# A change to a kernel

A Trainium2 kernel in raw Bass. Each change is traced through the code before it is run; then its result is given, and at the end why.

## The inputs

From the reference program:

~~~python
D_MODEL = 1024
BATCH = 1
SEQ = 512
DEPTH = 1
HEAD_DIM = 64
A_Q_HEADS = 8
A_KV_HEADS = 2
A_GROUP = A_Q_HEADS // A_KV_HEADS
B_GROUPS = ((128, 1), (512, 4), (2048, 16))
B_HEADS_PER_GROUP = 4
B_HEADS = B_HEADS_PER_GROUP * len(B_GROUPS)
GRID_W = 64
ROPE_THETA = 10000.0
Q_BLOCK = 128
N_EXPERTS = 16
EXPERT_FF = 1024
EC_CAPACITY_FACTOR = 2
NORM_EPS = 1e-6
NEG_INF = -1e30
A_Q_W = A_Q_HEADS * HEAD_DIM
A_KV_W = A_KV_HEADS * HEAD_DIM
B_W = B_HEADS * HEAD_DIM
B_OUT_W = B_HEADS_PER_GROUP * HEAD_DIM
N_IN = A_Q_W + 2 * A_KV_W + 3 * B_W + 2 * D_MODEL
kernel_name = "hybrid_gqa2drope_dilated_alibi_ecmoe"
_drawn_inputs = setup_inputs
def setup_inputs(seed: int = 0) -> dict:
    key = jax.random.key(seed)
    ks = jax.random.split(key, 16)
    f32 = jnp.float32
    nrm = lambda k, shape, fan_in: jax.random.normal(k, shape, f32) * (fan_in ** -0.5)
    gain = lambda k, shape: 1.0 + 0.02 * jax.random.normal(k, shape, f32)
    return {
        "x": jax.random.normal(ks[0], (BATCH, SEQ, D_MODEL), f32),
        "norm1_g": gain(ks[1], (DEPTH, D_MODEL)),
        "w_in": nrm(ks[2], (DEPTH, D_MODEL, N_IN), D_MODEL),
        "b_gates": 0.1 * jax.random.normal(ks[3], (DEPTH, 2 * D_MODEL), f32),
        "q_norm_g": gain(ks[4], (DEPTH, HEAD_DIM)),
        "k_norm_g": gain(ks[5], (DEPTH, HEAD_DIM)),
        "w_o_a": nrm(ks[6], (DEPTH, A_Q_W, D_MODEL), A_Q_W),
        "w_o_b": nrm(ks[7], (DEPTH, B_OUT_W, D_MODEL), B_OUT_W),
        "w_out": nrm(ks[8], (DEPTH, D_MODEL, D_MODEL), D_MODEL),
        "norm2_g": gain(ks[9], (DEPTH, D_MODEL)),
        "w_router": nrm(ks[10], (DEPTH, D_MODEL, N_EXPERTS), D_MODEL),
        "w_gate": nrm(ks[11], (DEPTH, N_EXPERTS, D_MODEL, EXPERT_FF), D_MODEL),
        "w_up": nrm(ks[12], (DEPTH, N_EXPERTS, D_MODEL, EXPERT_FF), D_MODEL),
        "w_down": nrm(ks[13], (DEPTH, N_EXPERTS, EXPERT_FF, D_MODEL), EXPERT_FF),
        "normf_g": gain(ks[14], (D_MODEL,)),
    }
def setup_inputs(seed=0):
    import zlib
    import numpy as np
    out = dict(_drawn_inputs(seed))
    spreads = {}
    factors = {'norm1_g': 7.175,
     'b_gates': 7.675,
     'q_norm_g': 8.0,
     'k_norm_g': 8.0,
     'norm2_g': 3.278,
     'normf_g': 2.876}
    for name, (base, spread) in spreads.items():
        noise = np.random.default_rng([zlib.crc32(name.encode()), seed]).standard_normal(out[name].shape)
        drawn = base * np.exp(spread * noise) if base else spread * noise
        out[name] = __import__('jax').numpy.asarray(drawn.astype(out[name].dtype))
    for name, factor in factors.items():
        out[name] = (out[name] * factor).astype(out[name].dtype)
    return out
~~~

## The kernel

This version passes the check below. Parts that the changes do not touch are left out, as marked.

~~~python
import math
from contextlib import ExitStack
import numpy as np
import concourse.bass as bass
from concourse import mybir
ALU = mybir.AluOpType
ACT = mybir.ActivationFunctionType
F32 = mybir.dt.float32
F32R = mybir.dt.float32r
AX = mybir.AxisListType.X
P = 128
SEQ = 512
D = 1024
NT = SEQ // P
KC = D // P
HD = 64
# ... lines 17 to 22 left out
NE = 16
FF = 1024
CAP = 2 * SEQ // NE
# ... lines 26 to 37 left out
RING = 4
SLOTS = 16
FIRST_PARTED, LAST_PARTED = range(8, 14), range(92, 96)
ONCE = (16, 7)
# ... lines 42 to 52 left out
def encoder_block(nc, x, norm1_g, w_in, b_gates, q_norm_g, k_norm_g, w_o_a, w_o_b, w_out, norm2_g,
# ... lines 54 to 64 left out
    def sb(name, shape, kib, dt=F32):
        return nc.alloc_sbuf_tensor_at(name, [P] + shape, dt, offset=base + int(kib * KIB))
# ... lines 67 to 76 left out
    W0 = 111.5
    x_in = sb("x_in", [NT, D], W0)
    g1_row = sb("g1_row", [D], W0 + 24)
    ones = sb("ones", [P], 76)
    rope_in = sb("rope_in", [2, NT, HD], W0 + 16)
    t1 = sb("t1", [A_HEADS + A_KV, HD], W0 + 16)
    t2 = sb("t2", [A_HEADS + A_KV, HD], W0 + 18.5)
    pT = sb("pT", [2, NT, SEQ], W0)
    probs_a = [sb(f"probs_a{i}", [SEQ], W0 + 16 + 2 * i) for i in range(3)]
    probs_b = [sb(f"probs_b{i}", [SEQ + 2 * P], W0 + at_) for i, at_ in enumerate((16, 19, 56))]
    vB = sb("vB", [NT, B_W], W0 + 22)
    vA = sb("vA", [NT, A_KV_W], W0 + 34)
    qA = sb("qA", [A_HEADS, SEQ], W0 + 36, F32R)
    kA = sb("kA", [A_KV, 2, SEQ], W0 + 52, F32R)
    dist = sb("dist", [NT, SEQ + 2 * P], W0 + 36)
    pT_dil = sb("pT_dil", [2, 2, SEQ], W0 + 48)
    q_parts = sb("q_parts", [2, A_HEADS, 2, HD], W0, F32R)
    k_parts = sb("k_parts", [2, A_KV, 3, HD], W0 + 8, F32R)
    squares = sb("squares", [D], W0 + 60)
    zA = sb("zA", [NT, A_HEADS + A_KV, HD], W0 + 60)
    qB = sb("qB", [NG, 2, SEQ], W0 + 60, F32R)
    kB = sb("kB", [2, NG, 2, SEQ], W0 + 72, F32R)
    qB_next = sb("qB_next", [2, SEQ], 105.5, F32R)
    stage_e = sb("stage_e", [2, SEQ], W0 + 60)
    m_a = sb("m_a", [SEQ], W0 + 48)
    m_b = sb("m_b", [SEQ], W0 + 50)
    mT_hi = sb("mT_hi", [KC, SEQ], W0 + 64, F32R)
    mT_lo = sb("mT_lo", [KC, SEQ], W0 + 80, F32R)
    x2 = sb("x2", [NT, D], 80)
    out_hi = sb("out_hi", [HALF_OUT, KC, P], W0, F32R)
    out_lo = sb("out_lo", [HALF_OUT, KC, P], W0 + 16, F32R)
    squares2 = sb("squares2", [D], 105.5)
# ... lines 109 to 114 left out
    slot_id = sb("slot_id", [CAP], 110)
    logit = sb("logit", [NT, NE], 110.25)
    w_rt = sb("w_rt", [KC, NE], 110.5)
    w_rt_wide = sb("w_rt_wide", [KC, 32], W0 + 28)
    four_parts = sb("four_parts", [2, P], W0 + 29)
    four_sum = sb("four_sum", [NE], W0 + 30)
    best = sb("best", [CAP], 101)
    left = sb("left", [2, SEQ // 2], 98)
    other = sb("other", [CAP], 100)
# ... lines 124 to 126 left out
    all_rows = sb("all_rows", [P], 102.5, F32R)
    same_row = sb("same_row", [2, NE, NT], 103)
    above = sb("above", [2, NE, NT], 105.5)
    within = sb("within", [2, NE, NT], 106, F32R)
    rank = sb("rank", [2, NE, NT], 106.5)
# ... lines 132 to 148 stand in the diff
    xin_next = sb("xin_next", [SEQ], 102)
    xin_of = (xin_next, act[:, 0, :])
    slot_aff = sb("slot_aff", [2, 2], 109.5)
    sum_hi = sb("sum_hi", [3, D], W0, F32R)
    sum_lo = sb("sum_lo", [3, D], W0 + 16, F32R)
    ident_r = sb("ident_r", [P], W0 + 12, F32R)
# ... lines 155 to 161 stand in the diff
    ssq, rstd = small[:, 32:36], small[:, 36:40]
    neg_half = small[:, 40:80]
    ssqA, rstdA = small[:, 80:120], small[:, 120:160]
    nmax, rsum, rinv = small[:, 160:164], small[:, 164:168], small[:, 168:172]
    smax, ssum, sinv = small[:, 172:176], small[:, 176:180], small[:, 180:184]
    ssq_half = small[:, 184:192]
    gq, gk = sb("gq", [HD], W0 + 70), sb("gk", [HD], W0 + 70.25)
    with ExitStack() as ctx:
# ... lines 170 to 172 left out
        bank = [psum[:, i, :] for i in range(8)]
# ... lines 174 to 227 left out
        w_slot_in = [sem(f"w_slot_in{i}") for i in range(SLOTS + len(ONCE))]
        w_slot_used = [sem(f"w_slot_used{i}") for i in range(SLOTS + len(ONCE))]
# ... lines 230 to 266 left out
        xin_done = sem("xin_done")
# ... lines 268 to 293 left out
        g_at = {g: n for n, g in enumerate(groups)}
        bank_of = [n % 4 for n, g in enumerate(groups) if g[0] == "tok"]
# ... lines 296 to 315 left out
        def tile_summed(eng, c, p=None):
            if p is None:
                p = 2 if c == NT - 1 else 1
# ... lines 319 to 327 stand in the diff
            if m in ONCE:
                return SLOTS + ONCE.index(m)
            return (m - sum(n < m for n in ONCE)) % SLOTS
        N_PARTS = 2 * len(HALVES) * PAIRS
        tenants = [[m for m in range(N_PARTS) if place_of(m) == i] for i in range(SLOTS + len(ONCE))]
        def turn_of(m):
            return tenants[place_of(m)].index(m)
        def wait_part_used(eng, m):
            eng.wait_ge(w_slot_used[place_of(m)], turn_of(m) + 1)
        def wait_place_free(eng, m):
# ... lines 338 to 346 stand in the diff
        A_LEAD = 3
        A_FILL = [min(N_COL_A * KC, A_LEAD + 2 + (i + 1) * (N_COL_A * KC - A_LEAD - 2) // (NA - 2)) for i in range(NA)]
        B_FILL = ([2, 3, 4, 5, 6, 8, 8, 8], [3, 6, 8, 8, 11, 14, 16, 16])
        def filled_at(plan, g):
            return next(i for i, steps in enumerate(plan) if steps >= KC * (g + 1))
# ... lines 352 to 362 left out
        def sum_of(c, f):
            return bank[SUM_BANKS[c] + f] if c in SUM_BANKS else x2[:, c, SEQ * f:SEQ * f + SEQ]
        def wait_sum(eng, c, f):
            if c in SUM_BANKS:
                eng.wait_ge(scattered, 8 * (PAIRS - 1) + LAST_PIECES.index((c, f)) + 1)
            else:
                eng.wait_ge(added, 8 * (PAIRS - 1) + f + 1)
# ... lines 370 to 393 left out
        def _(sp):
            def load_x(c):
                sp.dma_start(x_in[:, c, :], x_t[:, c, :]).then_inc(x_tile_in[c], 16)
            def load_strip(n):
                s = strips[n]
                if n >= RING:
                    wait_split(sp, n - RING)
                raw = w_raw[:, n % RING]
                done = w_raw_in[n % RING]
                if s[0] == "wo":
                    cols = slice(P * s[1], P * (s[1] + 1))
                    sp.dma_start(raw[:, 0:OA, :], w_oa_k[:, :, cols]).then_inc(done, 16)
                    sp.dma_start(raw[:, OA:OA + OB, :], w_ob_k[:, :, cols]).then_inc(done, 16)
                    return
                if s[0] == "out":
                    sp.dma_start(raw, w_out_k[:, :, P * s[1]:P * (s[1] + 1)]).then_inc(done, 16)
# ... lines 410 to 413 left out
                    col = COL_BK + (s[1] * B_HPG + 2 * s[2]) * HD
                else:
                    col = {"a": COL_A, "v": COL_BV, "ga": COL_GA, "gb": COL_GB}[s[0]] + P * s[1]
# ... lines 417 to 424 stand in the diff
                wait_place_free(sp, m)
                sp.dma_start(wslot[place][:, :, :].rearrange("p k n -> p (k n)"),
                             rows_of(m // 2)[:, n * (m % 2):n * (m % 2) + n]).then_inc(w_slot_in[place], 16)
            def load_half(half):
                if parted(half):
# ... lines 430 to 439 stand in the diff
                if n == 1:
                    for c in range(1, NT):
# ... lines 442 to 464 stand in the diff
                cols = slice(SEQ * f, SEQ * f + SEQ)
                if c == 0:
                    sp.wait_ge(fin_act_done, f + 1)
                else:
                    sp.wait_ge(fin_done, sum(t > 0 for t, _ in OUT_PIECES[:n + 1]))
                sp.dma_start(out_t[:, c, cols], fin[:, c, cols]).then_inc(out_written, 16)
            sp.wait_ge(out_written, 16 * 2 * NT)
        @block.gpsimd
        def _(pool):
# ... lines 474 to 480 left out
            def two_part_power(first_sum, second_sum, into, summed, n, begun, b, counted, done, first):
                pool.tensor_scalar(first_sum, first_sum, 1.0 / D, EPS, ALU.mult, ALU.add).then_inc(begun, 1)
                pool.wait_ge(begun, b)
                pool.wait_ge(summed, n)
                pool.tensor_scalar(into, second_sum, 1.0 / D, first_sum, ALU.mult, ALU.add).then_inc(counted, 1)
                pool.wait_ge(counted, first + 1)
                pool.tensor_tensor(into, into, neg_half[:, 0:1], ALU.pow).then_inc(done, 1)
            def rstd_of_x(c):
                pool.wait_ge(sumsq_done, c + 1)
                power(ssq[:, c:c + 1], rstd[:, c:c + 1], 1, D, ms_done, rstd_done, c)
# ... lines 491 to 496 left out
            for c in range(NT):
# ... lines 498 to 503 left out
                power(ssq[:, c:c + 1], rstd[:, c:c + 1], 1, D, ms_done, rstd2, NT + c)
# ... lines 505 to 509 left out
            for n, (c, h) in enumerate(LOW_BY_POOL):
# ... lines 511 to 516 left out
            for i, c in enumerate(LAST_TILES):
                pool.wait_ge(ssq3, 2 * i + 1)
                two_part_power(ssq_half[:, 2 * c:2 * c + 1], ssq_half[:, 2 * c + 1:2 * c + 2], rstd[:, c:c + 1],
                               ssq3, 2 * i + 2, ssq3_summed, i + 1, ms_done, rstd3, 2 * NT + i)
        @block.scalar
        def _(act_):
# ... lines 523 to 530 left out
            def high_hT(c):
                act_.wait_ge(x_turned, c + 1)
                act_.activation(hT_hi[:, :, P * c:P * c + P], turned_two[c % 2], ACT.Copy).then_inc(hT_hi_done, 1)
            def split_hi(n):
# ... lines 535 to 542 left out
                raw, hi, _ = parts_of(n)
                act_.activation(hi, raw, ACT.Copy).then_inc(w_hi_done, 1)
# ... lines 545 to 555 left out
            high_hT(2)
            split_hi(2)
            high_hT(3)
            split_hi(3)
# ... lines 560 to 566 stand in the diff
            def read_tok(kind, p, c):
                n = g_at[("tok", kind, p, c)]
                src = bank[bank_of[n]][:, 0:2 * P]
                act_.wait_ge(proj_done, n + 1)
                if kind == "v":
                    act_.activation(vB[:, c, 2 * P * p:2 * P * (p + 1)], src, ACT.Copy)\
                        .then_inc(proj_read_act, 1)
                elif p < 2:
                    act_.activation(zA[:, c, 4 * p:4 * p + 4, :], src.rearrange("p (h d) -> p h d", d=HD),
                                    ACT.Copy).then_inc(proj_read_act, 1)
                else:
                    act_.activation(zA[:, c, 8:10, :], src[:, 0:P].rearrange("p (h d) -> p h d", d=HD), ACT.Copy)
                    act_.activation(vA[:, c, :], src[:, P:2 * P], ACT.Copy).then_inc(proj_read_act, 1)
            def read_turned(c):
                for b in range(3):
# ... lines 582 to 585 left out
                    if b < 2:
                        act_.activation(qA[:, 4 * b:4 * b + 4, cols], src, ACT.Copy, scale=SCALE)\
                            .then_inc(a_turned_read, 1)
                    else:
                        dst = kA[:, :, :, cols].rearrange("p k v i -> p (k v) i")
                        act_.activation(dst, src, ACT.Copy).then_inc(a_turned_read, 1)
# ... lines 592 to 610 left out
            def read_probs(u):
                head, c = divmod(u, NT)
# ... lines 613 to 616 left out
                last = act_.activation(pT[:, head % 2, :, cols],
                                       tp[(0, 3)[u % 2]][:, :].rearrange("p (k i) -> p k i", i=P), ACT.Copy)
                if u >= NA:
                    last = act_.activation(pT_dil[:, head % 2, :, cols],
                                           tp[1][:, 0:2 * P].rearrange("p (g i) -> p g i", i=P), ACT.Copy)
                last.then_inc(pT_done, 1)
            def read_o(i):
                act_.wait_ge(pv_done, i + 1)
                act_.activation(oT_hi[:, i, :], tp[2][:, :], ACT.Copy).then_inc(o_hi_done, 1)
            def high_col(g, hh):
                _, kind, grp, hp = col_groups[g]
                act_.wait_ge(proj_done, N_TOK + g + 1)
                src = bank[bank_of[N_TOK + g]]
                half = slice(HD * hh, HD * hh + HD)
# ... lines 631 to 657 left out
            for hp in range(2):
# ... lines 659 to 665 left out
                for u in range(first, end + 2):
# ... lines 667 to 681 left out
                    for g in range(2) if hp else ():
                        if u == first + filled_at(B_FILL[1], g) + 2:
                            n = g_at[("gate", 0, g)]
                            act_.wait_ge(proj_done, n + 1)
                            act_.activation(stage_e[:, g, :], bank[bank_of[n]], ACT.Copy)\
# ... lines 687 to 694 left out
            for j in range(KC):
# ... lines 696 to 710 left out
                act_.activation(mT_hi[:, j, :], m_a[:, :], ACT.Copy).then_inc(m_hi_done, 1)
            for n in range(len(strips) - RING, len(strips)):
                split_hi(n)
            def square_x2(n, c, p, cols, into):
# ... lines 715 to 717 left out
                act_.activation(squares2[:, cols], x2[:, c, cols], ACT.Square, accum_out=into).then_inc(sumsq2, 1)
            def square_tile(c):
                square_x2(c, c, None, slice(0, D), ssq[:, c:c + 1])
            def square_most(c):
                square_x2(c, c, 1, slice(0, D - 2 * P), ssq[:, c:c + 1])
            def square_rest(c):
                square_x2(c + 1, c, None, slice(D - 2 * P, D), ssq_half[:, 0:1])
            def read_h2(c):
# ... lines 726 to 728 left out
                act_.activation(h2T[:, c % 2, 0:HALF, :],
                                tp[2 * (c % 2)][:, :].rearrange("p (k i) -> p k i", i=P), ACT.Copy)\
                    .then_inc(h2T_act_done, 1)
            def route_exp(c):
                act_.wait_ge(smax_done, c + 1)
                act_.activation(logit[:, c, :], logit[:, c, :], ACT.Exp,
                                accum_out=ssum[:, c:c + 1]).then_inc(sexp_done, 1)
# ... lines 736 to 742 stand in the diff
                act_.activation(four_parts[:, :, :].rearrange("p c i -> p (c i)"), bank[logit_bank[1]][:, P:3 * P],
                                ACT.Copy).then_inc(four_parts_read, 1)
            def read_two(c):
                read_four_parts()
            for step, c in ((square_tile, 0), (square_tile, 1), (read_h2, 0), (read_h2, 1), (high_xn, 0),
# ... lines 748 to 750 left out
                step(c)
            act_.wait_ge(proj_done, len(groups))
            for n, (c, h) in enumerate(LOW_BY_POOL):
                cols = slice(SEQ * h, SEQ * h + SEQ)
                if n == 0:
                    act_.wait_ge(sumsq2, NT + 1)
                    act_.wait_ge(logits_done, NT)
# ... lines 758 to 764 stand in the diff
            def high_sum(c):
                act_.wait_ge(added, 8 * (PAIRS - 2) + 2 * c + 2)
                act_.activation(sum_hi[:, SUM_TILES.index(c), :], x2[:, c, :], ACT.Copy).then_inc(sum_hi_done, 1)
            def read_first_xin(n):
                act_.wait_ge(gathered, n + 1)
                act_.activation(xin_next[:, 2 * P * n:2 * P * n + 2 * P], bank[6 + n][:, 0:2 * P], ACT.Copy)\
                    .then_inc(xin_read, 1)
            def read_xin(p, f):
                act_.wait_ge(gathered, xin_count(p, f))
                act_.wait_ge(xin_turned, xin_count(p, f) - 2)
                act_.activation(xin_of[f][:, :], bank[6 + f][:, :], ACT.Copy).then_inc(xin_read, 1)
            def sigmoid(i):
                wait_part_used(act_, part_at(i // 2, w_gate, 1, i % 2, HALF - 1))
# ... lines 778 to 780 left out
            def read_act(i):
                act_.wait_ge(act_turned, i + 1)
                act_.activation(actT[:, i % 2, :, :],
                                bank[2 * (i % 2)][:, :].rearrange("p (k i) -> p k i", i=P),
                                ACT.Copy).then_inc(actT_done, 1)
            def high_y(p, e):
                wait_part_used(act_, part_at(p, w_down, 1, e, HALF - 1))
                if p and e == 0:
                    act_.wait_ge(added, 8 * p)
                for f in range(2):
                    act_.activation(y_hi[CAP * e:CAP * e + CAP, SEQ * f:SEQ * f + SEQ],
                                    bank[4 + e][CAP * f:CAP * f + CAP, :], ACT.Copy).then_inc(y_hi_done, 1)
# ... lines 793 to 795 left out
            for p in range(PAIRS):
                if p == PAIRS - 1:
                    act_.wait_ge(give_turned, PAIRS)
                    act_.dma_start(gf[0:1, :], normf_g).then_inc(gf_in, 16)
                    act_.activation(ident_r[:, :], ident[:, :], ACT.Copy).then_inc(ident_r_done, 1)
# ... lines 801 to 803 left out
                    for f in range(2):
                        act_.activation(gf[:, SEQ * f:SEQ * f + SEQ], bank[2 + f][:, :], ACT.Copy).then_inc(gf_done, 1)
                sigmoid(2 * p)
                if p == PAIRS - 1:
# ... lines 808 to 812 left out
                if p + 1 < PAIRS:
# ... lines 814 to 827 left out
            for f in range(2):
                cols = slice(SEQ * f, SEQ * f + SEQ)
                act_.activation(fin[:, 0, cols], fin[:, 0, cols], ACT.Copy, scale=rstd[:, 0:1]).then_inc(fin_act_done, 1)
        @block.tensor
        def _(pe):
# ... lines 833 to 855 left out
            def res_steps(p, c, k0, k1, parts_done=None):
# ... lines 857 to 863 left out
                for k in range(k0, k1):
                    if parts_done is not None:
                        pe.wait_ge(parts_done, k + 1)
                    mm = split_product(bank[bank_of[n]][:, 0:width * P], k, KC, [t[:, k, cols] for t in (mT_hi, mT_lo)],
                                       [w[:, some, k, :] for w in parts])
                if k1 == KC:
                    mm.then_inc(proj_done, 1)
            def tok_steps(group, n0, act_parts, k0, k1):
# ... lines 872 to 878 left out
                for k in range(k0, k1):
                    mm = split_product(bank[bank_of[n]][:, 0:2 * P], k, KC, [t[:, k, cols] for t in act_parts],
                                       [w[:, s:s + 2, k, :] for w in (w_hi, w_lo)])
                if k1 == KC:
                    mm.then_inc(proj_done, 1)
            def tok_group(group, n0, act_parts):
                tok_steps(group, n0, act_parts, 0, KC)
            def col_steps(group, n0, k0, k1):
# ... lines 887 to 890 left out
                for k in range(k0, k1):
                    mm = split_product(bank[bank_of[n]], k, KC, [w[:, n0 % RING, k, :] for w in (w_hi, w_lo)],
                                       [t[:, k, :] for t in (hT_hi, hT_lo)])
                if k1 == KC:
                    mm.then_inc(proj_done, 1)
# ... lines 896 to 913 left out
            def first_group(c):
# ... lines 915 to 932 left out
                for k in range(KC):
                    mm = pe.matmul(into, hT_lo[:, k, cols], w_hi[:, s:s + 2, k, :], start=False, stop=(k == KC - 1))
                mm.then_inc(proj_done, 1)
# ... lines 936 to 939 left out
            for f in range(2):
                mm = pe.matmul(bank[2 + f][:, :], ones[0:1, :], g1_row[0:1, SEQ * f:SEQ * f + SEQ],
                               start=True, stop=True)
            mm.then_inc(g1_spread, 1)
# ... lines 944 to 962 left out
            def scores_a(u):
# ... lines 964 to 966 left out
                for v in range(2):
                    mm = pe.matmul(pp[u % 3][:, :], qA[:, h, P * c:P * c + P],
                                   kA[:, h // (A_HEADS // A_KV), v, :], start=(v == 0), stop=(v == 1))
                mm.then_inc(score_done, 1)
            def scores_b(u):
# ... lines 972 to 975 left out
                for g in range(NG):
                    dst = scores_two[u % 2][:, 0:SEQ] if g == 0 else \
                        scores_two[u % 2][:, SEQ + P * (g - 1):SEQ + P * g]
                    for v in range(2):
                        keys = kB[:, head % 2, g, v, :] if g == 0 else kB[:, head % 2, g, v, cols]
                        mm = pe.matmul(dst, q_of(head // 2, head % 2, g)[:, cols], keys, start=(v == 0), stop=(v == 1))
                mm.then_inc(score_done, 1)
# ... lines 983 to 995 left out
            def values_a(i):
# ... lines 997 to 1000 left out
                for k in range(NT):
                    for hh in range(2):
                        mm = pe.matmul(tp[2][HD * hh:HD * hh + HD, :], vA[:, k, HD * kv:HD * kv + HD],
                                       pT[:, hh, k, :], start=(k == 0), stop=(k == NT - 1))
                mm.then_inc(pv_done, 1)
            def values_b(hp):
# ... lines 1007 to 1013 left out
                for g in range(1, NG):
                    for c in range(NT):
                        for hh in range(2):
                            v0 = HD * (g * B_HPG + 2 * hp + hh)
                            cols = slice(P * c, P * c + P)
                            mm = pe.matmul(tp[2][HD * hh:HD * hh + HD, cols], vB[:, c, v0:v0 + HD],
                                           pT_dil[:, hh, g - 1, cols], start=False, stop=(g == NG - 1),
                                           skip_group_check=True)
                mm.then_inc(pv_done, 1)
# ... lines 1023 to 1074 left out
            for j in range(KC):
# ... lines 1076 to 1084 left out
                for b, (k0, k1) in enumerate(((0, OA), (OA, OA + OB))):
                    for k in range(k0, k1):
                        mm = split_product(tp[2 * (j % 2) + b][:, :], k - k0, k1 - k0,
                                           [w[:, n0 % RING, k, :] for w in (w_hi, w_lo)],
                                           [t[:, k, :] for t in (oT_hi, oT_lo)])
                    mm.then_inc(branch_done, 1)
# ... lines 1091 to 1099 left out
            def route(c, k0=0, k1=KC):
# ... lines 1101 to 1104 left out
                for k in range(k0, k1):
                    mm = pe.matmul(bank[logit_bank[c]][:, 0:NE], h2T[:, c % 2, k, :], w_rt[:, k, :],
                                   start=(k == 0), stop=(k == KC - 1))
                if k1 == KC:
                    mm.then_inc(logits_done, 1)
            def route_two():
# ... lines 1111 to 1113 left out
                for k in range(KC):
                    j = k % 4
                    mm = pe.matmul(bank[logit_bank[1]][32 * j:32 * j + 32, P:3 * P], w_rt_wide[:, k, :],
                                   h2T[:, 0:2, k, :], start=(k < 4), stop=(k >= 4))
                mm.then_inc(four_parts_done, 1)
# ... lines 1119 to 1171 left out
            def gather_slots(p, into):
# ... lines 1173 to 1177 left out
                for c in range(NT):
                    mm = pe.matmul(into[:, 0:4], pick[:, c, :, :], aff_parts[:, c, 2 * p:2 * p + 2, :],
                                   start=(c == 0), stop=(c == NT - 1))
                mm.then_inc(slots_gathered, 1)
            def gather_first(c, n):
                cols = slice(2 * P * n, 2 * P * n + 2 * P)
                for part in (xn_hi, xn_lo):
                    mm = pe.matmul(bank[6 + n][:, 0:2 * P], pick[:, c, :, :], part[:, c, cols],
                                   start=(c == 0 and part is xn_hi), stop=(c == NT - 1 and part is xn_lo))
                if c == NT - 1:
                    mm.then_inc(gathered, 1)
# ... lines 1189 to 1194 left out
            def gather(p, f):
# ... lines 1196 to 1201 left out
                for c in range(NT):
                    for part in (xn_hi, xn_lo):
                        mm = pe.matmul(bank[6 + f][:, :], pick[:, c, :, :], part[:, c, cols],
                                       start=(c == 0 and part is xn_hi), stop=(c == NT - 1 and part is xn_lo))
                mm.then_inc(gathered, 1)
            def turn_xin(p, f):
                pe.wait_ge(xin_read, xin_count(p, f))
                for k in range(HALF):
                    t = pe.transpose(bank[6 + f][:, P * k:P * k + P], xin_of[f][:, P * k:P * k + P], ident[:, :])
                t.then_inc(xin_turned, 1)
            def turn_pick(p, into):
                for c in range(NT):
                    t = pe.transpose(into[:, P * c:P * c + P],
                                     pick[:, c, :, :].rearrange("p a s -> p (a s)").bitcast(F32),
# ... lines 1216 to 1247 stand in the diff
                    part = act[:, i % 2, :].rearrange("p (i k) -> p k i", k=NT)[:, k, :]
                    t = pe.transpose(bank[2 * (i % 2)][:, P * k:P * k + P], part, ident[:, :])
                t.then_inc(act_turned, 1)
            def down(p, e, between):
                pe.wait_ge(actT_done, 2 * p + e + 1)
                if p:
                    pe.wait_ge(y_lo_done, 4 * (p - 1) + 2 * e + 2)
                    if p < PAIRS - 1 or e == 0:
# ... lines 1256 to 1260 left out
                for h in range(2):
                    for k in range(HALF):
                        m = part_at(p, w_down, h, e, k)
                        if k % PART == 0:
                            wait_part_in(pe, m)
                        for f in range(2):
                            mm = pe.matmul(bank[4 + e][CAP * f:CAP * f + CAP, :],
                                           actT[:, e, k, CAP * h:CAP * h + CAP],
                                           wslot[place_of(m)][:, k % PART, SEQ * f:SEQ * f + SEQ],
                                           start=(h == 0 and k == 0), stop=(h == 1 and k == HALF - 1))
                        if k % PART == PART - 1:
                            mm.then_inc(w_slot_used[place_of(m)], 1)
                        between(HALF * h + k)
            def scatter(p, tiles):
                pe.wait_ge(give_done, p + 1)
                pe.wait_ge(y_lo_done, 4 * p + 4)
                for c in tiles:
                    for f in range(2):
                        if c >= 2:
                            pe.wait_ge(added, 8 * p + 2 * (c - 2) + f + 1)
                        elif c and p + 1 < PAIRS:
                            pe.wait_ge(xin_done, xin_count(p + 1, f))
                        for part in (y_hi, y_lo):
                            mm = pe.matmul(bank[added_bank(c, f)][:, :], give[:, p % 2, P * c:P * c + P],
                                           part[:, SEQ * f:SEQ * f + SEQ], start=(part is y_hi), stop=(part is y_lo))
                        mm.then_inc(scattered, 1)
# ... lines 1287 to 1296 left out
            def between_gates(p):
                def first(step):
                    if step == 1:
                        turn_first_xin(1)
                    if step == 3:
# ... lines 1302 to 1313 left out
            def spread_gf():
                pe.wait_ge(gf_in, 16)
                pe.wait_ge(ones_row_set, 1)
                pe.wait_ge(give_done, PAIRS)
                for f in range(2):
                    mm = pe.matmul(bank[2 + f][:, :], ones_row[0:1, :], gf[0:1, SEQ * f:SEQ * f + SEQ],
                                   start=True, stop=True)
                mm.then_inc(gf_spread, 1)
# ... lines 1322 to 1379 left out
            for n, (c, f) in enumerate(LAST_PIECES):
                pe.wait_ge(y_lo_done, 4 * (PAIRS - 1) + 2 + f + 1)
                into = sum_of(c, f) if c in SUM_BANKS else bank[4 + f]
                for part in (y_hi, y_lo):
                    mm = pe.matmul(into[:, :], give[:, (PAIRS - 1) % 2, P * c:P * c + P],
                                   part[:, SEQ * f:SEQ * f + SEQ], start=(part is y_hi and c not in SUM_BANKS),
                                   stop=(part is y_lo), skip_group_check=True)
                mm.then_inc(scattered, 1)
        @block.vector
        def _(dve):
            steps = [0]
            def settle(ins):
                ins.then_inc(dve_step, 1)
                steps[0] += 1
                dve.wait_ge(dve_step, steps[0])
# ... lines 1395 to 1485 left out
            def low_col(g, hh):
                _, kind, grp, hp = col_groups[g]
                dve.wait_ge(col_hi_done, 2 * g + hh + 1)
                src = bank[bank_of[N_TOK + g]]
                half = slice(HD * hh, HD * hh + HD)
# ... lines 1491 to 1554 left out
            for j in range(KC):
# ... lines 1556 to 1569 left out
                for b, m in enumerate((m_a, m_b)):
# ... lines 1571 to 1581 left out
            def add_residual(p, c):
# ... lines 1583 to 1587 left out
                part = x2[:, c, P * first:P * (first + width)]
                dve.tensor_tensor(part, part, bank[bank_of[n]][:, 0:P * width], ALU.add).then_inc(proj_read_dve, 1)
            def read_h2(c, n=None, k0=HALF, k1=KC):
                dve.wait_ge(x2_turned, c + 1 if n is None else n)
                if c >= 2 and k0 == HALF:
                    dve.wait_ge(logits_done, c - 1)
                dve.tensor_copy(h2T[:, c % 2, k0:k1, :],
                                tp[2 * (c % 2) + 1][:, P * (k0 - HALF):P * (k1 - HALF)]
                                .rearrange("p (k i) -> p k i", i=P)).then_inc(h2T_dve_done, 1)
            def route_max(c):
# ... lines 1598 to 1600 left out
                dve.tensor_scalar(logit[:, c, :], bank[logit_bank[c]][:, 0:NE], smax[:, c:c + 1], rstd[:, c:c + 1],
# ... lines 1602 to 1604 left out
                settle(dve.reciprocal(sinv[:, c:c + 1], ssum[:, c:c + 1]))
                dve.tensor_scalar(aff[:, c, :], logit[:, c, :], sinv[:, c:c + 1], None, ALU.mult)\
                    .then_inc(aff_done, 1)
            def low_xn(c, h):
# ... lines 1609 to 1615 stand in the diff
            dve.wait_ge(gains_in, 16 * 3)
            settle(dve.tensor_tensor(w_rt[:, :, :], w_rt[:, :, :], g2.unsqueeze(2).to_broadcast([P, KC, NE]),
                                     ALU.mult))
            for c in range(NT):
# ... lines 1620 to 1638 left out
            read_h2(3, NT, HALF, KC - 2)
# ... lines 1640 to 1653 left out
            for r in range(CAP // 8):
                eight = best[lanes, 8 * r:8 * r + 8]
                settle(dve.max(eight, row))
                if r < CAP // 8 - 1:
# ... lines 1658 to 1682 left out
            def make_pick(p, tiles=range(NT)):
                part = slice(tiles[0], tiles[-1] + 1)
                wide = [P, len(tiles), 2, CAP]
                place = slot_id[:, :].unsqueeze(1).unsqueeze(1).to_broadcast(wide)
                own = pos[:, part, 2 * p:2 * p + 2].unsqueeze(3).to_broadcast(wide)
                if p:
                    dve.wait_ge(give_turned, p)
                dve.tensor_tensor(pick[:, part, :, :], place, own, ALU.is_equal).then_inc(pick_done, 1)
            def read_first_turned(n):
# ... lines 1692 to 1694 left out
                dve.tensor_tensor(xinT[:, 2 * n:2 * n + 2, :],
                                  bank[4 + n][:, 0:2 * P].rearrange("p (k i) -> p k i", i=P), gain, ALU.mult)\
                    .then_inc(xin_done, 1)
            def read_turned_xin(p, f):
                dve.wait_ge(xin_turned, xin_count(p, f))
                gain = g2_rows[:, HALF * f:HALF * f + HALF].unsqueeze(2).to_broadcast([P, HALF, P])
                dve.tensor_tensor(xinT[:, HALF * f:HALF * f + HALF, :],
                                  bank[6 + f][:, :].rearrange("p (k i) -> p k i", i=P), gain, ALU.mult)\
                    .then_inc(xin_done, 1)
# ... lines 1704 to 1710 left out
            def read_give(p, src):
                dve.wait_ge(give_turned, p + 1)
                dve.tensor_copy(give[:, p % 2, :], src[:, :]).then_inc(give_done, 1)
            def activate(i):
# ... lines 1715 to 1718 left out
                wait_part_used(dve, part_at(i // 2, w_up, 1, i % 2, HALF - 1))
# ... lines 1720 to 1723 left out
            def low_y(p, e):
                for f in range(2):
                    dve.wait_ge(y_hi_done, 4 * p + 2 * e + f + 1)
                    rows, cols = slice(CAP * e, CAP * e + CAP), slice(SEQ * f, SEQ * f + SEQ)
                    dve.tensor_tensor(y_lo[rows, cols], bank[4 + e][CAP * f:CAP * f + CAP, :],
                                      y_hi[rows, cols].bitcast(F32), ALU.subtract).then_inc(y_lo_done, 1)
# ... lines 1730 to 1776 left out
            for f in range(2):
                part = x2[:, 2, SEQ * f:SEQ * f + SEQ]
                dve.wait_ge(scattered, 8 * (PAIRS - 1) + LAST_PIECES.index((2, f)) + 1)
# ... lines 1780 to 1791 left out
def shape_constants():
    f = np.float32
    token = NT * np.arange(P)[:, None] + np.arange(NT)[None, :]
    half = HD // 2
# ... lines 1796 to 1830 left out
~~~

## The check

Each version is built for the chip and then run in the instruction-level simulator with its race detector on. The run must end, and the outputs must be finite and agree with the reference within bounds. A version can fail by a data race, a semaphore race, a deadlock, NaN or inf, wrong values, a read of memory that it has not written, or a refusal by the build. The simulator fills memory that was never written with NaN and refuses most reads of bytes that still belong to an earlier tile.

## Change 1, to the kernel above

~~~diff
--- before.py
+++ after.py
@@ -132,17 +132,18 @@
     HALF = KC // 2
     PART = HALF // 2
     wide_slot = [sb(f"wslot{i}", [HALF * D], kib) for i, kib in
-                 enumerate((W0 + 32, 0, 16, W0 + 48, 32, 64, W0 + 64, W0 + 80))]
+                 enumerate((W0 + 48, 0, 16, W0 + 64, W0 + 80, 32, 48, W0 + 32))]
+    double_slot = {i: sb(f"double_slot{i}", [KC * D], kib) for i, kib in ((7, W0 + 32), (1, 0), (3, W0 + 64), (5, 32))}
     wslot = [wide[:, PART * D * i:PART * D * (i + 1)].rearrange("p (k n) -> p k n", n=D)
              for wide in wide_slot for i in range(2)]
-    wslot += [sb(f"wslot_once{i}", [PART, D], 48 + 8 * i) for i in range(2)]
+    wslot += [sb(f"wslot_once{i}", [PART, D], 64 + 8 * i) for i in range(2)]
     xn_hi = sb("xn_hi", [NT, D], W0, F32R)
     xn_lo = sb("xn_lo", [NT, D], W0 + 16, F32R)
     xn_raw = [sb(f"xn_raw{i}", [SEQ], kib) for i, kib in enumerate((107.5, 96))]
-    y_hi = sb("y_hi", [D], 48, F32R)
-    y_lo = sb("y_lo", [D], 52, F32R)
-    give = sb("give", [2, SEQ], 56, F32R)
-    actT = sb("actT", [2, NT, P], 60)
+    y_hi = sb("y_hi", [D], 64, F32R)
+    y_lo = sb("y_lo", [D], 68, F32R)
+    give = sb("give", [2, SEQ], 72, F32R)
+    actT = sb("actT", [2, NT, P], 76)
     xinT = sb("xinT", [KC, 2 * CAP], 96)
     pick = sb("pick", [NT, 2, CAP], 100, F32R)
     act = sb("act", [2, SEQ], 105.5)
@@ -155,7 +156,7 @@
     gf = sb("gf", [D], 100)
     ones_row = sb("ones_row", [P], 111)
     fin = sb("fin", [NT, D], W0)
-    junk = sb("junk", [2, SEQ], 60)
+    junk = sb("junk", [2, SEQ], 76)
     g2 = small[:, 8:16]
     g2_rows = small[:, 192:200]
     bg = small[:, 16:32]
@@ -319,9 +320,19 @@
             eng.wait_ge(proj_read_dve, N_COL + g_at[("res", p, c)] - RES0 + 1)
         HALVES = [(w, h, e) for e in range(2) for h in range(2) for w in (w_gate, w_up)]
         HALVES += [(w_down, h, e) for e in range(2) for h in range(2)]
+        BY_MATRIX = [(w, h, e) for e in range(2) for w in (w_gate, w_up) for h in range(2)] + HALVES[8:]
         PAIRS = NE // 2
         def part_at(p, matrix, h, e, k):
-            return 2 * (len(HALVES) * p + HALVES.index((matrix, h, e))) + k // PART
+            return 2 * (len(HALVES) * p + halves_of(p).index((matrix, h, e))) + k // PART
+        def halves_of(p):
+            return BY_MATRIX if p else HALVES
+        def first_of_transfer(m):
+            half = m // 2
+            if parted(half):
+                return m
+            return 4 * (half // 2) if doubled(half) else 2 * half
+        def doubled(half):
+            return half % len(HALVES) < 8 and FIRST_PARTED.stop <= half < (PAIRS - 1) * len(HALVES)
         def parted(half):
             return half < SLOTS // 2 or half in FIRST_PARTED or half in LAST_PARTED
         def place_of(m):
@@ -338,9 +349,9 @@
             if turn_of(m):
                 eng.wait_ge(w_slot_used[place_of(m)], turn_of(m))
         def wait_part_in(eng, m):
-            if m % 2 and not parted(m // 2):
+            if first_of_transfer(m) != m:
                 return
-            own = [n for n in tenants[place_of(m)] if n <= m and (n % 2 == 0 or parted(n // 2))]
+            own = [n for n in tenants[place_of(m)] if n <= m and first_of_transfer(n) == n]
             eng.wait_ge(w_slot_in[place_of(m)], 16 * len(own))
         col_groups = [g for g in groups if g[0] == "col"]
         N_COL_A = 2 * NG + 1
@@ -417,8 +428,9 @@
                 sp.dma_start(raw, w_in_k[:, :, col:col + P]).then_inc(done, 16)
             def rows_of(half):
                 p, entry = divmod(half, len(HALVES))
-                matrix, h, e = HALVES[entry]
-                return matrix[0, 2 * p + e].rearrange("(h p k) n -> h p (k n)", h=2, p=P)[h]
+                matrix, h, e = halves_of(p)[entry]
+                order = "(h p k) n -> h p (k n)" if matrix is w_down else "(p h k) n -> h p (k n)"
+                return matrix[0, 2 * p + e].rearrange(order, h=2, p=P)[h]
             def load_part(m):
                 n = PART * D
                 place = place_of(m)
@@ -430,10 +442,24 @@
                     load_part(2 * half)
                     load_part(2 * half + 1)
                     return
+                if doubled(half):
+                    if half % 2:
+                        return
+                    for m in range(2 * half, 2 * half + 4):
+                        wait_place_free(sp, m)
+                    p, entry = divmod(half, len(HALVES))
+                    matrix, _, e = halves_of(p)[entry]
+                    place = place_of(2 * half)
+                    sp.dma_start(double_slot[place // 2][:, :],
+                                 matrix[0, 2 * p + e].rearrange("(p k) n -> p (k n)", p=P)).then_inc(w_slot_in[place], 16)
+                    return
                 wait_place_free(sp, 2 * half)
                 wait_place_free(sp, 2 * half + 1)
                 place = place_of(2 * half)
                 sp.dma_start(wide_slot[place // 2][:, :], rows_of(half)).then_inc(w_slot_in[place], 16)
+            def load_first(*places):
+                for i in places:
+                    load_part(tenants[i][0])
             load_x(0)
             for n in range(len(strips)):
                 load_strip(n)
@@ -442,23 +468,20 @@
                         load_x(c)
                 if strips[n] == ("wo", 2):
                     sp.wait_ge(pv_done, OA + OB)
-                    load_half(0)
+                    load_first(14, 15)
                 if strips[n] == ("out", D // P - 1):
                     sp.wait_ge(branch_done, 2 * KC)
                     for c in range(NT):
                         sp.dma_start(x2[:, c, :], x_t[:, c, :]).then_inc(x_again_in[c], 16)
                     sp.wait_ge(proj_done, g_at[("gate", KC - 1, 1)] + 1)
-                    load_half(1)
-            load_half(2)
+                    load_first(2, 3)
+            load_first(4, 5)
             sp.wait_ge(m_lo_done, KC)
-            load_part(6)
-            load_part(8)
+            load_first(0, 1)
             wait_split(sp, len(strips) - 1)
-            load_part(9)
-            load_part(10)
+            load_first(10, 11)
             sp.wait_ge(proj_done, len(groups))
-            for m in (7, 11, 12, 13, 14, 15, 16, 17):
-                load_part(m)
+            load_first(6, SLOTS + 1, 7, 8, 9, 12, 13, SLOTS)
             for half in range(9, len(HALVES) * PAIRS):
                 load_half(half)
             for n, (c, f) in enumerate(OUT_PIECES):
@@ -560,7 +583,7 @@
             for dst, src in ((g2, norm2_g[0]), (bg, b_gates[0])):
                 act_.dma_start(dst, src.rearrange("(k p) -> p k", p=P),
                                allow_slow_non_contiguous=True).then_inc(gains_in, 16)
-            act_.dma_start(g2_rows, norm2_g[0].rearrange("(h p k) -> p h k", h=2, p=P),
+            act_.dma_start(g2_rows, norm2_g[0].rearrange("(p h k) -> p h k", h=2, p=P),
                            allow_slow_non_contiguous=True).then_inc(gains_in, 16)
             act_.dma_start(w_rt[:, :, :], w_router[0].rearrange("(k p) e -> p k e", p=P)).then_inc(router_in, 16)
             act_.dma_start(slot_id[:, :], slots).then_inc(router_in, 16)
@@ -736,7 +759,7 @@
             def high_xn(c):
                 act_.wait_ge(rstd2, c + 1)
                 act_.activation(xn_hi[:, c, :].rearrange("p (h k i) -> p h k i", h=2, k=HALF),
-                                x2[:, c, :].rearrange("p (h i k) -> p h k i", h=2, k=HALF), ACT.Copy,
+                                x2[:, c, :].rearrange("p (i h k) -> p h k i", h=2, k=HALF), ACT.Copy,
                                 scale=rstd[:, c:c + 1]).then_inc(xn_hi_done, 1)
             def read_four_parts():
                 act_.wait_ge(four_parts_done, 1)
@@ -758,7 +781,7 @@
                 if n >= 2:
                     act_.wait_ge(xn_lo_pool, n - 1)
                 act_.activation(xn_raw[n % 2][:, :].rearrange("p (k i) -> p k i", k=HALF),
-                                x2[:, c, cols].rearrange("p (i k) -> p k i", k=HALF), ACT.Copy,
+                                x2[:, c, :].rearrange("p (i h k) -> p h k i", h=2, k=HALF)[:, h], ACT.Copy,
                                 scale=rstd[:, c:c + 1]).then_inc(xn_copied, 1)
             act_.wait_ge(aff_done, NT)
             act_.activation(aff_parts[:, :, :, 0], aff[:, :, :], ACT.Copy).then_inc(aff_hi_done, 1)
@@ -1216,32 +1239,33 @@
                                      ident[:, :])
                 t.then_inc(give_turned, 1)
             def gate_up(p, e, between):
-                for h in range(2):
-                    if p or h:
+                steps = [(n, h, k) for n in range(2) for h in range(2) for k in range(HALF)]
+                if p == 0:
+                    steps.sort(key=lambda step: step[1])
+                for step, (n, h, k) in enumerate(steps):
+                    m = part_at(p, (w_gate, w_up)[n], h, e, k)
+                    if k == 0 and (p or h):
                         pe.wait_ge(xin_done, xin_count(p, h))
-                    if h == 0 and p == PAIRS - 1 and e:
+                    if step == 0 and p == PAIRS - 1 and e:
                         pe.wait_ge(gf_done, 2)
-                    if h == 0 and p:
+                    if step == 0 and p:
                         pe.wait_ge(actT_done, 2 * p - 1 + e)
                         if e == 0:
                             pe.wait_ge(slot_aff_done, 4 * (p + 1))
                         else:
                             pe.wait_ge(give_done, p + 1)
-                    for n, w in enumerate((w_gate, w_up)):
-                        for k in range(HALF):
-                            m = part_at(p, w, h, e, k)
-                            if k % PART == 0:
-                                wait_part_in(pe, m)
-                            if m < 2 and k % PART == 0:
-                                pe.wait_ge(xin_done, m + 1)
-                            for f in range(2):
-                                mm = pe.matmul(bank[2 * e + n][CAP * f:CAP * f + CAP, :],
-                                               xinT[:, HALF * h + k, CAP * e:CAP * e + CAP],
-                                               wslot[place_of(m)][:, k % PART, SEQ * f:SEQ * f + SEQ],
-                                               start=(h == 0 and k == 0), stop=(h == 1 and k == HALF - 1))
-                            if k % PART == PART - 1:
-                                mm.then_inc(w_slot_used[place_of(m)], 1)
-                            between(2 * HALF * h + HALF * n + k)
+                    if k % PART == 0:
+                        wait_part_in(pe, m)
+                    if m < 2 and k % PART == 0:
+                        pe.wait_ge(xin_done, m + 1)
+                    for f in range(2):
+                        mm = pe.matmul(bank[2 * e + n][CAP * f:CAP * f + CAP, :],
+                                       xinT[:, HALF * h + k, CAP * e:CAP * e + CAP],
+                                       wslot[place_of(m)][:, k % PART, SEQ * f:SEQ * f + SEQ],
+                                       start=(h == 0 and k == 0), stop=(h == 1 and k == HALF - 1))
+                    if k % PART == PART - 1:
+                        mm.then_inc(w_slot_used[place_of(m)], 1)
+                    between(step)
             def turn_act(i):
                 pe.wait_ge(act_done, i + 1)
                 for k in range(NT):
@@ -1609,7 +1633,8 @@
                 dve.wait_ge(xn_hi_done, c + 1)
                 cols = slice(SEQ * h, SEQ * h + SEQ)
                 dve.scalar_tensor_tensor(xn_lo[:, c, cols].rearrange("p (k i) -> p k i", k=HALF),
-                                         x2[:, c, cols].rearrange("p (i k) -> p k i", k=HALF), rstd[:, c:c + 1],
+                                         x2[:, c, :].rearrange("p (i h k) -> p h k i", h=2, k=HALF)[:, h],
+                                         rstd[:, c:c + 1],
                                          xn_hi[:, c, cols].rearrange("p (k i) -> p k i", k=HALF).bitcast(F32),
                                          ALU.mult, ALU.subtract).then_inc(xn_lo_done, 1)
             dve.wait_ge(router_in, 16 * 2)
~~~

### Trace

1. Hunks in order.
- Buffers: `wide_slot` addresses reordered, with 48 in place of 64; `double_slot` views of 32 KiB added; `wslot_once`, `y_hi`, `y_lo`, `give`, `actT` and `junk` move from 48..64 to 64..80 KiB.
- Bookkeeping: `BY_MATRIX`, `halves_of`, `first_of_transfer`, `doubled`, and `wait_part_in` (semaphores `w_slot_in`).
- Loads: `rows_of` row order, the doubled DMA, `load_first` and its call sites.
- Feature order: `g2_rows`, `high_xn`, the `xn_raw` copy, `low_xn`.
- `gate_up`: step order (banks `2*e+n`, `w_slot_used`, `xin_done`).

2. Do the new places collide? One wide slot is `HALF*D*4` = 16 KiB. The old set was W0+32, 0, 16, W0+48, 32, 64, W0+64, W0+80, plus once-parts at 48 and 56. The new wide set is W0+48, 0, 16, W0+64, W0+80, 32, 48, W0+32, plus once-parts at 64 and 72. Both cover 0..80 and W0+32..W0+96. `x2` begins at 80. `y_hi` 64..68, `y_lo` 68..72, `give` 72..76 and `actT` 76..80 lie over the once-parts exactly as they did at 48..64; `junk` still aliases `actT`. No collision is added.

3. Are the doubles laid over the right pairs? `place_of(m)` is (m-2)%16 for m≥17, so half g≥9 has wide index (g-1)%8. Half 14 gives 5, 16 gives 7, 18 gives 1; half 24 gives 7, 26 gives 1, 28 gives 3, 30 gives 5. Pairs 5/6 sit at 32,48; 7/0 at W0+32,W0+48; 1/2 at 0,16; 3/4 at W0+64,W0+80. Each is contiguous and its `double_slot` starts on the first. The highest byte is W0+96, as before.

4. Is the first load order safe against earlier occupants? `tenants[i][0]` gives 14→15, 15→17, 2→2, 3→3, 4→4, 5→5, 0→0, 1→1, 10→11, 11→12, 6→6, 17→7, 7→8, 8→9, 9→10, 12→13, 13→14, 16→16: all of 0..17 once. By region, ("wo",2) fills W0+32..48, which `load_half(0)` did. 0..16 and 16..32 keep their points. After `m_lo_done` W0+48..64 is filled, formerly parts 6 and 8. After `wait_split` 32..48, formerly 9 and 10. After the last `proj_done`, 48..80 and W0+64..96, the same set. Thus `mT_hi` and `mT_lo` are overwritten only after their last reader. Every region keeps its guard.

5. Could reuse of a doubled place overrun PE? Half 14 loads m=28..31 at places 10..13. Place 10 has tenants [11, 28, ...], so `turn_of(28)`=1 and SP waits for `w_slot_used`≥1; the loop does this for all four. A middle trip, half 24, has m=48..51 at places 14,15,0,1. The newest predecessor consumed is 16 parts earlier (35 for 51), used before 48 is needed, so SP and PE do not close a cycle. The last doubled half pair is 82? 82%12=10 is not below 8; it is 78,79 (entries 6,7). Halves 84..91 load singly and 92..95 are parted.

6. Do the `w_slot_in` counts match? Part m=28 has `first_of_transfer`=4*(14//2)=28, so it is waited for; 29, 30 and 31 return 28 and are skipped. Place 10 got 16 from m=11 and 16 from the double, and `own`=[11,28] gives 32. Place 12 (m=30) gets nothing and counts nothing. Single half 20 at m=40, place 6, is its own first. The skipped parts are read by PE after its own wait at step 0 or 8, since `BY_MATRIX` orders (w,0,e),(w,1,e) and the steps loop runs n, then h. One DMA is outstanding per semaphore, because the next load waits for the uses. The counts agree.

7. Are the weight rows those of `xinT`? The doubled load puts row 8p+k at chunk k; `"(p h k) n"` puts 8p+4h+k in half h. `xn_hi` column 512h+128k+i holds feature 8i+4h+k, through `"p (i h k) -> p h k i"`. After the transpose, partition i of chunk 4h+k is that feature. `low_xn` and `xn_raw` use the same view with `[:, h]`. `g2_rows[p,4h+k]` becomes g2[8p+4h+k]. `w_down` keeps `(h p k)`, matching the unchanged `turn_act`. The router reads `h2T`, not `xn`. The chain is consistent.

8. Are the new operands legal and written? The low copies now read x2 columns of both halves; `high_xn` on ACT already reads the whole row, and DVE waits `xn_hi_done`. Partition stays dim 0, later dims are element steps inside a row. The doubled DMA has 32 KiB contiguous per partition, 128 partitions on both sides; the Trainium skill's DMA page puts the HWDGE ceiling at 65,535 descriptors per engine, far above this.

9. `gate_up` for p=0: `steps.sort` by h is stable, so gate h0, up h0, gate h1, up h1: the old order, matching `HALVES`. `m < 2` waits stay. For p≥1 the bank-free waits remain at step 0, before either bank `2*e` or `2*e+1` is written. Start comes at h=0,k=0 and stop at h=1,k=3 per bank; the two f groups occupy partitions 0..63 and 64..127, different quadrants, so, by the skill's PSUM page, one's `first_mm` does not clear the other.

10. ACT can now read gate bank `2*e` halfway through while PE writes `2*e+1`. Those are different banks. `sigmoid` waits part (w_gate,1), after which gate is complete. If its result goes into `act[:, 0]`, which is also `xin_of[1]`, the gate's h=1 matmuls have already waited `xin_done` for f=1, so the staging is finished. For the second buffer, `actT_done` at step 0 shows the earlier transpose read it.

11. Does the earlier h=1 wait, at step 4 instead of 8 for p≥1, hang? It hangs only if the xin half needs, directly or through another engine, PE work behind that wait, such as a `between` hook at steps 4..7 of that same call. Printed evidence: `scatter(p)` with c=1 itself waits `xin_done` for pair p+1, and the pair-0 hook calls `turn_first_xin(1)` at step 1, in an unchanged order. The p≥1 hooks and the calls of `turn_xin` are left out, so this stays the residual doubt.

12. Weighing: addresses, counts, layouts and bank guards close. The riskiest new access is the 32 KiB doubled DMA over two wide slots, closed by `for m in range(2 * half, 2 * half + 4): wait_place_free(sp, m)`. The earlier xin wait is the remaining possible hang, unsupported by the printed lines. The forecast is that the version passes.

Verdict before the run: it passes the check (chance of passing: 83 in 100).

### Result

The version read memory that it had not written, or went out of bounds.

~~~text
RuntimeError: Attempt to read data for sbuf tensor wslot5_120 (id: 77) accessed memory that's potentially conflicting with
  - double_slot5_126 (line 66, 
~~~

## Trying a fix

The message, cut after `(line 66, `, names a read through `wslot5_120` of bytes it assigns to `double_slot5_126`. `double_slot` 5 starts at 32 KiB, where wide slot 5 lies. Half 14, the first doubled half, has m=28 and place (28-2)%16=10, so the added DMA writes `double_slot[5]`. PE reads that part in `gate_up(1, 0, ...)` at step 8 as `wslot[place_of(m)]`, a view of another tensor over those bytes. The added `sp.dma_start(double_slot[place // 2][:, :],` set it off, with the `wslot` operand kept. Addresses and counts agree; the owning tensor does not. A repair must read every doubled part through the tensor its DMA wrote, in both wide slots. Changing the PE operand keeps the single DMA; `down` reads no doubled part.

~~~diff
--- before.py
+++ after.py
@@ -334,4 +334,10 @@
         def doubled(half):
             return half % len(HALVES) < 8 and FIRST_PARTED.stop <= half < (PAIRS - 1) * len(HALVES)
+        def weights_of(m):
+            if not doubled(m // 2):
+                return wslot[place_of(m)]
+            first = first_of_transfer(m)
+            at = PART * D * (m - first)
+            return double_slot[place_of(first) // 2][:, at:at + PART * D].rearrange("p (k n) -> p k n", n=D)
         def parted(half):
             return half < SLOTS // 2 or half in FIRST_PARTED or half in LAST_PARTED
@@ -1262,5 +1268,5 @@
                         mm = pe.matmul(bank[2 * e + n][CAP * f:CAP * f + CAP, :],
                                        xinT[:, HALF * h + k, CAP * e:CAP * e + CAP],
-                                       wslot[place_of(m)][:, k % PART, SEQ * f:SEQ * f + SEQ],
+                                       weights_of(m)[:, k % PART, SEQ * f:SEQ * f + SEQ],
                                        start=(h == 0 and k == 0), stop=(h == 1 and k == HALF - 1))
                     if k % PART == PART - 1:
~~~

For m=28 to 31 the offsets 0, 8, 16 and 24 KiB in `double_slot[5]` are the bytes of places 10 to 13, now read through their writer. Every doubled transfer starts at wide slot 1, 3, 5 or 7, so the lookup succeeds. Semaphores and space are unchanged, and later single loads rewrite whole slots. The refused read came at step 8, after the earlier xin wait of pair 1 at step 4 had passed. Faults in later pairs could still be hidden. Chance of passing: 88 in 100.

The patched version passed the check.

The run confirms that the mismatch of tensors stopped the version and that nothing else printed fails the check; the patched version was not run on a chip. The patch only quiets the check: `weights_of(m)` yields the same addresses, and no byte, wait or transfer changes. It gives up nothing of the change. The message names no instruction, so that the refused read came "at step 8" is inferred from the code.

## Why change 1 failed

The stated check decides it: most reads are refused while their bytes still belong to another tensor, this matmul's among them, and `sb` makes a new tensor at a fixed offset, whatever already lies there.

Before the change, the large loads wrote `wide_slot`, the parts wrote `wslot`, and `wslot`, apart from its two once-parts, is built from `wide_slot`, so writer and reader shared a tensor.

Only the checker objects: by the code the DMA fills the very bytes PE wants, and `wait_part_in` orders them.

The trace in hindsight. Step 3 is true but stopped short: "Each is contiguous and its `double_slot` starts on the first." The arithmetic is right, but matching addresses were taken as sufficient. Step 1 called the `double_slot` tensors "views"; each is a separate `sb(f"double_slot{i}", ...)` allocation. Step 2 left them out of its list, so its "No collision is added" is false for this checker: each overlaps two wide slots.

Step 8, on new operands, checked shape and descriptor limits but never asked under which name the matmul's bytes were written. Step 12 closed the doubled DMA with `wait_place_free`, which orders reuse of a place and says nothing about that.

The place arithmetic and semaphore counts of steps 3 to 6 hold on recount, and the patched version passed with them unchanged. The doubt of step 11, the earlier xin wait, did not turn into a hang in that run.

To carry over. When a change adds a second fixed-offset tensor over existing buffers and writes through it, check that the readers of the bytes so written use that same tensor or slices of it; equal addresses and correct semaphores do not satisfy this checker.
